# A change to a kernel

A Trainium2 kernel in raw Bass. Each change is traced through the code before it is run; then its result is given, and at the end why.

## The inputs

From the reference program:

~~~python
D_MODEL = 1024
BATCH = 1
SEQ = 256
DEPTH = 2
DEC_BATCH = 8
DEC_SEQ = 4
PAST_LEN = 2048
PAGE_SIZE = 128
N_META = 16
CHUNK = 64
HA = 4
DK_A = 128
DV_A = 128
HB = 4
DK_B = 128
DV_B = 128
HC = 4
DK_C = 128
DV_C = 128
HD = 4
DK_D = 64
DV_D = 128
CONV_W = 4
GLA_RANK = 16
GLA_TAU = 16.0
D_FF = 2816
N_EXPERTS = 8
TOP_K = 2
MOE_FF = 1408
ROPE_BASE = 10000.0
LN_EPS = 1e-5
NORM_EPS = 1e-6
ALPHA = (2 * DEPTH) ** 0.25
BETA = (8 * DEPTH) ** -0.25
MIX0 = HA * DV_A + HB * DV_B
MIX1 = HC * DV_C + HD * DV_D
QKV_C = 2 * HC * DK_C + HC * DV_C
SPLITS0 = (HA * DK_A, HA * DK_A, HA * DV_A, HA * DV_A, HB * DK_B, HB * DK_B, HB * DV_B, HB * DV_B, HB, HB)
SPLITS1 = (QKV_C, HC * DV_C, HC, HC, HD * DK_D, HD * DK_D, HD * DV_D, HD * DV_D, GLA_RANK)
P0 = sum(SPLITS0)
P1 = sum(SPLITS1)
kernel_name = 'hybrid_retention_mlstm_gdn_gla_step'
~~~

The reference program's inputs, by name, type and shape:

~~~text
x_prompt: float32 [1, 256, 1024]
x_sample: float32 [8, 4, 1024]
state_ret: float32 [8, 4, 128, 128]
state_mlstm_c: float32 [8, 4, 128, 128]
state_mlstm_n: float32 [8, 4, 128]
state_mlstm_m: float32 [8, 4]
state_gdn: float32 [8, 4, 128, 128]
state_gdn_conv: float32 [8, 3, 1536]
state_gla: float32 [8, 4, 64, 128]
meta_tokens: float32 [16, 1024]
w_in0: float32 [1024, 4104]
ret_norm_g: float32 [512]
mlstm_gate_bias: float32 [8]
mlstm_norm_g: float32 [512]
w_out0: float32 [1024, 1024]
ln0_mix_g: float32 [1024]
ln0_mix_b: float32 [1024]
ffn0_w_gate: float32 [1024, 2816]
ffn0_w_up: float32 [1024, 2816]
ffn0_w_down: float32 [2816, 1024]
ln0_ffn_g: float32 [1024]
ln0_ffn_b: float32 [1024]
w_in1: float32 [1024, 3608]
gdn_conv_w: float32 [4, 1536]
gdn_a_log: float32 [4]
gdn_dt_bias: float32 [4]
gdn_norm_g: float32 [512]
gla_w_alpha: float32 [16, 256]
gla_b_alpha: float32 [256]
gla_norm_g: float32 [512]
w_out1: float32 [1024, 1024]
ln1_mix_g: float32 [1024]
ln1_mix_b: float32 [1024]
moe_w_router: float32 [1024, 8]
moe_b_router: float32 [8]
moe_w_gate: float32 [8, 1024, 1408]
moe_w_up: float32 [8, 1024, 1408]
moe_w_down: float32 [8, 1408, 1024]
ln1_ffn_g: float32 [1024]
ln1_ffn_b: float32 [1024]
~~~

## The kernel

This version passes the check below. Parts that the changes do not touch are left out, as marked.

~~~python
import math
from contextlib import ExitStack
import concourse.bass as bass
from concourse import mybir
D, KT = 1024, 8
NMETA, SEQ, NB, NS = 16, 256, 8, 4
TP, TS = NMETA + SEQ, NB * NS
T = TP + TS
TILES = [(0, 128), (128, 128), (256, T - 256)]
R2 = T - 256
PR2 = TP - 256
H = 4
HT = H * T
FT = 11
NE = 8
FE = 2
UN = FT + KT
UC = UN - FT + 1
# ... lines 19 to 43 left out
SLOT, MAIN, OVER = 128, 8, 4
NTILE = MAIN + OVER
MFF = 1408
UNIT = 2 * MFF
GUK, DNQ = 8, 4
UPE = GUK + DNQ
RAW, HIS = 5, 4
CM = dict(tri=(0, 128), iota=(128, 128), tid=(256, 3), thr=(259, 13), e128=(272, 8), d896=(280, 8), o4=(288, 4), urow=(292, 12), one8=(304, 8))
NM = 312
TILE_AT = list(range(NTILE))
SEQUENCE = [("g", 0), ("g", 1), ("d", 0)] + [x for i in range(2, NTILE) for x in (("g", i), ("d", i - 1))] + [("d", NTILE - 1)]
UNITS = [(kind, i, q) for kind, i in SEQUENCE for q in range(GUK if kind == "g" else DNQ)]
OWN = [TILE_AT[i] < MAIN for _, i, _ in UNITS]
FILLS = [sum(OWN[m] == OWN[n] for m in range(n % RAW, n + 1, RAW)) for n in range(len(UNITS))]
# ... lines 58 to 64 stand in the diff
    SBUF0 = -(-nc.sbuf_base // 32) * 32
    F32 = mybir.dt.float32
    ALU, ACT, AX = mybir.AluOpType, mybir.ActivationFunctionType, mybir.AxisListType
    MUL, ADD, SUB, MAX, MIN = ALU.mult, ALU.add, ALU.subtract, ALU.max, ALU.min
    EXP, LN, COPY, IDN, SQR, SILU, SIGM = ACT.Exp, ACT.Ln, ACT.Copy, ACT.Identity, ACT.Square, ACT.Silu, ACT.Sigmoid
# ... lines 70 to 88 left out
        "lo": [("a_", NU0), ("f0_", UN * FE + UC), ("q_", NU1), ("b_", 4)],
    }
    CHAINS = {
        "router_pe": [("x_log", 2), ("x_rank", 1), ("x_idx", 1)], "router_dve": [("x_lt", 1), ("x_lm", 1), ("x_mask", 1), ("x_hot", 1), ("x_index", 1), ("x_spread", 1)],
        "tok_act": [("r_vtok", 3), ("r_ktok", 3), ("m_tok", 6), ("g_tok_a", 3), ("l_tok", 6)],
# ... lines 94 to 104 stand in the diff
        "fill3": [("p_ld3", 128), ("q_ld3", 80), ("u_ld3", 16 * 20)], "fill4": [("p_ld4", 128), ("q_ld4", 80), ("u_ld4", 16 * 20)],
        "proj_pe": [("a_pe", 48), ("q_pe", NU1), ("b_pe", 8)], "proj_ev": [("a_ev", 40), ("q_ev", len(REST)), ("b_ev", 8)],
        "moe_consts": [("ld_l1", 64), ("ld_cm", 16)], "x_store": [("ld_x0", 16), ("st_x", 48)],
        "gather0": [("st_rp", 16), ("xg_ld0", 96)], "gather1": [("st_mp", 16), ("xg_ld1", 96)],
        "turn_pe": [("g_ot", 2), ("l_ot", 2)], "turn_act": [("g_otT", 2), ("l_otT", 2)], "seg_dve": [("g_wq", 4), ("l_wq", 4)],
# ... lines 110 to 123 left out
    def s(name):
        kind = WHERE.get(name, (name, 0))[0]
        if kind not in sems:
            sems[kind] = ctx.enter_context(nc.semaphore(kind))
        return sems[kind]
    def at(name, n):
        return s(name), n + WHERE.get(name, (name, 0))[1]
    with ctx:
# ... lines 132 to 138 left out
        def split(name, at_, shape):
            return nc.alloc_sbuf_tensor_at(name, shape, F32R, offset=SBUF0 + 4 * at_)
# ... lines 141 to 149 left out
        dring = sb("dring", [128, 4 * FT * 128])
# ... lines 151 to 159 left out
        xsplit = {n: [split(f"x_{n}_{part}", where[i], [128, KT, T]) for i, part in enumerate(("hi", "lo"))]
# ... lines 161 to 164 left out
        PS = ctx.enter_context(nc.psum_tensor("PS", [128, 8, 512], F32))
# ... lines 166 to 260 left out
        SOLVE = [("split", None, SDT, None, None),
# ... lines 262 to 321 left out
        xg = [[split(f"xg_{part}{b}", p_at + 1024 * (2 * b + i), [128, KT, SLOT]) for i, part in enumerate(("hi", "lo"))] for b in range(2)]
        hT_at = [hi_at[3] + UNIT, wr_at + UNIT]
        hT = [[split(f"ht_{part}{b}", hT_at[b] + MFF * i, [128, FT, SLOT]) for i, part in enumerate(("hi", "lo"))] for b in range(2)]
        xtok1 = carve(proj, 4864, 3072, 3, D)
        xgt_at = st_at + 2 * UNIT
        xgt = [nc.alloc_sbuf_tensor_at(f"xg_tok{b}", [128, D], F32, offset=SBUF0 + 4 * (xgt_at + D * b)) for b in range(2)]
        sact, hrow = zf[:, 0:MFF], mixf[:, 0:MFF]
        orow = [zf[:, MFF:MFF + D], mixf[:, MFF:MFF + D]]
        PSf = PS[:].rearrange("p a b -> p (a b)")
        lnrow = xT[:].rearrange("p a b -> p (a b)")[:, 0:2 * D].rearrange("p (a b) -> p a b", a=2)
        both = [nc.alloc_sbuf_tensor_at(f"both{i}", [128, 2, D], F32, offset=SBUF0 + 4 * at_) for i, at_ in enumerate((p_at, p_at + 2 * D, xgt_at))]
# ... lines 333 to 342 left out
        GPIECES = [(512 * b, min(512, UNIT - 512 * b)) for b in range(6)]
        def dpieces(q):
            at_, end = UNIT * q, UNIT * (q + 1)
# ... lines 346 to 364 left out
        groups = [(I["w_out1"], c) for c in (0, 512)]
# ... lines 366 to 375 left out
        def _(sp):
# ... lines 377 to 380 left out
            def unit1(n):
                if n >= PRAW:
                    sp.wait_ge(*at("q_pe", n - PRAW + 1))
                sp.dma_start(praw[n % PRAW][:], I["w_second"][n]).then_inc(s(f"q_ld{n % PRAW}"), 16)
            def unit0(n):
                if n >= PRAW:
                    sp.wait_ge(*unit0_done(n - PRAW))
                sp.dma_start(praw[n % PRAW][:], I["w_first"][n]).then_inc(s(f"p_ld{n % PRAW}"), 16)
            sp.dma_start(xT[:, 0:4, :], I["x_cols"][:, 0:4, :]).then_inc(s("ld_x0"), 16)
            unit0(0)
            sp.dma_start(xT[:, 4:8, :], I["x_cols"][:, 4:8, :]).then_inc(s("ld_x1"), 16)
            unit0(1)
            unit0(2)
            sp.dma_start(wsm[0], I["w_gates0"]).then_inc(s("ld_wsm"), 16)
            unit0(3)
            unit0(4)
            sp.dma_start(gates0[0:4, :], I["gate_cols"][:, 0:2]).then_inc(s("ld_r"), 16)
            sp.dma_start(m0[0:4, 0:8], I["m_rows"]).then_inc(s("ld_r"), 16)
            sp.dma_start(r4[0:4, :], I["c_rows"]).then_inc(s("ld_r"), 16)
            sp.dma_start(vec[:, 0:NVEC + NCONV], I["vec_cols"]).then_inc(s("ld_r"), 16)
            sp.dma_start(nT[:, 0:32], I["n_cols"]).then_inc(s("ld_r"), 16)
            sp.dma_start(cst[:, 0:N0], I["c_layer0"]).then_inc(s("ld_c0"), 16)
            sp.dma_start(cc[:], I["c_common"]).then_inc(s("ld_cc"), 16)
            for n in range(PRAW, NU0):
                if n == 35:
                    sp.wait_ge(*at("xlo", 3))
                    sp.dma_start(xT[:], I["x_cols"]).then_inc(s("ld_x2"), 16)
                unit0(n)
                if n == 8:
                    sp.dma_start(stA[:], I["state_ret"].rearrange("b h d e -> d (b h) e")).then_inc(s("ld_stA"), 16)
                if n == 31:
                    sp.wait_ge(*at("m_att", 4))
                    sp.dma_start(stB[:], I["state_mlstm_c"].rearrange("b h d e -> d (b h) e")).then_inc(s("ld_stB"), 16)
# ... lines 414 to 419 left out
            def ffn_half(e, is_last):
# ... lines 421 to 431 left out
                for q in range(2, 4):
                    sp.wait_ge(*at("f0_lo", e * UN + (UC + FT + 2 * q - 2)))
# ... lines 434 to 442 left out
            for n in range(NU1):
                if n in (0, 4):
                    sp.wait_ge(*at("f0_lo", UC + UN * (FE - 1) + FT - 1 + n // 4))
# ... lines 446 to 472 left out
        def _(pe):
            mm = PEE.matmul
            def tr(out, in_, n):
                return PEE.transpose(out, in_, ident[0:n, 0:n])
# ... lines 477 to 579 left out
            def warm(n, bank=7):
                for _ in range(n):
                    mm(PS[:, bank, :], ident, cc[:], start=True, stop=True)
# ... lines 583 to 599 left out
            def ffn():
# ... lines 601 to 603 left out
                def half(e, is_last):
# ... lines 605 to 614 left out
                    for d in range(KT):
                        pe.wait_ge(*at("f0_lo", e * UN + (UC + FT + d + 1)))
                        pe.wait_ge(*at("f0_down_ev", e * KT + d + 1))
                        for j in range(FT):
                            if d == 0 and j >= FT - 2:
                                pe.wait_ge(*at("f0_hid_ev", e * FT + j + 2))
# ... lines 621 to 628 left out
            def rotate(half):
                pe.wait_ge(*at("ld_c0", 16))
                pe.wait_ge(*at("a_ev", 4 + 4 * half))
# ... lines 632 to 819 left out
            def solve(k):
                for i in range(3):
# ... lines 822 to 824 left out
                    what, out, lhs, rhs, _ = SOLVE[k]
# ... lines 826 to 837 left out
            for n in range(NU1):
# ... lines 839 to 854 left out
                if n == 6:
                    pe.wait_ge(*at("g_sqn", 1))
                    pe.wait_ge(*at("g_eq", 1))
                    pe.wait_ge(*at("g_dx", 4))
# ... lines 859 to 861 left out
                if n == 9:
                    pe.wait_ge(*at("g_l2a", 1))
                    pe.wait_ge(*at("g_kb", 1))
                    for h in range(H):
                        for a, w in TILES:
                            last = mm(PS[0:w, h, a:a + w], P[:, 4 + h, a:a + w], kb[:, h, a:a + w], start=True, stop=True)
                        last.then_inc(s("g_aa"), 1)
# ... lines 869 to 876 left out
                if n == 11:
                    pe.wait_ge(*at("g_tok_d", 1))
                    tokens(4, 2, 4).then_inc(s("g_kt"), 1)
                if n in (13, 14):
                    pe.wait_ge(*at("g_sqn", 2))
                    pe.wait_ge(*[at("g_tok_d", 3), at("g_l2a", 2)][n - 13])
# ... lines 883 to 897 left out
                if n == 20:
                    pe.wait_ge(*at("g_tok_d", 4))
# ... lines 900 to 902 left out
            pe.wait_ge(*at("g_tok_d", 6))
# ... lines 904 to 906 left out
            for i, (a, n) in enumerate(TILES):
                for h in range(H):
                    last = mm(PS[:, i, n * h:n * h + n], rhsk[0:n, i, 128 * h:128 * h + 128], SRT[0:n, h, a:a + n], start=True, stop=True)
                last.then_inc(s("g_w"), 1)
            for i, (a, n) in enumerate(TILES):
# ... lines 912 to 914 left out
                if i > 0:
                    pe.wait_ge(*at("g_s", i))
                    pe.wait_ge(*at("g_wev", 3))
# ... lines 918 to 927 left out
                if i < 2:
                    warm(3, 4)
                    pe.wait_ge(*at("g_ua", i + 1))
# ... lines 931 to 934 left out
                    last.then_inc(s("g_spe"), 1)
                    warm(i + 1, 4)
            pe.wait_ge(*at("g_wev", 3))
# ... lines 938 to 944 left out
            pe.wait_ge(*at("g_ua", 3))
# ... lines 946 to 1048 left out
            for half in range(2):
                pe.wait_ge(*at("n1m_x", half + 1))
                for k in range(4 * half, 4 * half + 4):
                    mm(PS[0:NE, 5, 0:T], wrt[:, k, :], xT[:, k, :], start=k == 0, stop=False)
            mm(PS[0:NE, 5, 0:T], brt[0:1, :], ones[0:1, 0:1].to_broadcast([1, T]), start=False, stop=True).then_inc(s("x_log"), 1)
            for i, (a, n) in enumerate(TILES):
                for half in range(2):
                    b = (2 * i + half) % 5
                    if b == 0 and i:
                        pe.wait_ge(*at("x_tok", 1))
                    for k in range(4):
                        last = tr(PS[0:n, b, 128 * k:128 * k + 128], xT[:, 4 * half + k, a:a + n], 128)
                    if half or i == 2:
                        last.then_inc(s("x_tp"), 1)
                if i == 0:
                    pe.wait_ge(*at("x_lt", 1))
                    for j, (c, r) in enumerate(TILES):
                        last = tr(PS[0:r, 6, 8 * j:8 * j + 8], lgT[:, c:c + r], NE)
# ... lines 1067 to 1073 left out
            warm(4)
            pe.wait_ge(*at("x_hot", 1))
            for j in range(6):
                r = 128 if j < 4 else R2
                last = mm(PS[:, 6, 0:NTILE], hot[0:r, j, :], named[0:r, j // 2, j % 2, :], start=j == 0, stop=j == 5)
            last.then_inc(s("x_idx"), 1)
            def turn_spread():
                warm(1)
                pe.wait_ge(*at("x_spread", 1))
                for i, (a, n) in enumerate(TILES):
# ... lines 1084 to 1109 stand in the diff
                            mm(PSf[:, a:a + w], x_lo, w_hi[:, a:a + w], start=False, stop=False)
                        pe.wait_ge(*at("u_lo", n + 1))
                        for a, w in pieces:
                            last = mm(PSf[:, a:a + w], x_hi, w_lo[:, a:a + w], start=False, stop=k == GUK - 1)
                        if pieces[0][0] == 0 and k == GUK - 1:
# ... lines 1115 to 1126 stand in the diff
                for j, a, d, w in dpieces(q):
                    o = PSf[:, 3072 + d:3072 + d + w]
                    mm(o, h[0][:, j, :], w_hi[:, a:a + w], start=j == 0, stop=False)
                    mm(o, h[1][:, j, :], w_hi[:, a:a + w], start=False, stop=False)
                pe.wait_ge(*at("u_lo", n + 1))
                for j, a, d, w in dpieces(q):
                    last = mm(PSf[:, 3072 + d:3072 + d + w], h[0][:, j, :], w_lo[:, a:a + w], start=False, stop=j == FT - 1)
# ... lines 1134 to 1144 stand in the diff
                    down(i - 1, q)
                turn_hidden(i)
                if i + 1 < NTILE:
                    turn_tokens(i + 1)
                for q in range(2, DNQ):
                    down(i - 1, q)
            for q in range(DNQ):
                down(NTILE - 1, q)
            def sum_mm(i, start):
                a, n = TILES[i]
                pe.wait_ge(*at("y_sum", i + 1))
                for half in range(2):
                    last = mm(PS[0:n, 2 * i + half, :], ident[0:n, 0:n], xtok1[0:n, i, 512 * half:512 * half + 512], start=start, stop=not start)
                return last
            def last_mm(i, start):
                a, n = TILES[i]
                for half in range(2):
                    if i == 0:
                        pe.wait_ge(*at("o_last", half + 1))
                    last = mm(PS[0:n, 2 * i + half, :], spreadT[:, a:a + n], orow[(NTILE - 1) % 2][:, 512 * half:512 * half + 512], start=start, stop=not start)
# ... lines 1165 to 1172 left out
        def _(act):
# ... lines 1174 to 1184 left out
            def x_hi(where, chunk, src, ready):
                act.wait_ge(*ready)
                k = slice(4 * chunk, 4 * chunk + 4)
                A(xsplit[where][0][:, k, :], src[:, k, :], COPY).then_inc(s("xhi"), 1)
            def proj_hi(i):
# ... lines 1190 to 1193 left out
                A(proj_parts(i, 0), raw_proj(g, i % 2), COPY).then_inc(s("b_hi"), 1)
            def unit0_hi(n):
# ... lines 1196 to 1198 left out
                A(phi[n % PHI][:], praw[n % PRAW][:], COPY).then_inc(s("a_hi"), 1)
            def unit1_hi(n):
# ... lines 1201 to 1203 left out
                A(phi[n % PHI][:], praw[n % PRAW][:], COPY).then_inc(s("q_hi"), 1)
# ... lines 1205 to 1211 left out
            def o_ev(h, bank):
                act.wait_ge(*at("r_o", h + 1))
                A(xT[:, h, :], PS[:, bank, 0:T], COPY).then_inc(s("r_oev"), 1)
            def carry(h, bank):
                act.wait_ge(*at("m_eb", h + 1))
                A(ebc[:, h, :], PS[:, bank, 0:344], COPY).then_inc(s("m_ebc"), 1)
# ... lines 1218 to 1223 left out
            def m_tok(n_, bank):
# ... lines 1225 to 1227 left out
                A(dst[0:n, i, :], PS[0:n, bank, :], COPY).then_inc(s("m_tok"), 1)
# ... lines 1229 to 1232 left out
            for n in range(32):
# ... lines 1234 to 1248 left out
                if n == 13:
                    for i in range(3):
                        act.wait_ge(*at("r_vt", i + 1))
                        A(vtok[0:TILES[i][1], i, :], PS[0:TILES[i][1], 3 + i, :], COPY).then_inc(s("r_vtok"), 1)
                if n == 15:
                    for i in range(3):
                        act.wait_ge(*at("r_kt", i + 1))
                        A(ktok[0:TILES[i][1], i, :], PS[0:TILES[i][1], i, :], COPY).then_inc(s("r_ktok"), 1)
# ... lines 1257 to 1266 left out
                if n == 29:
                    act.wait_ge(*at("r_state_pe", 4))
                    A(pst[:], PS[:, 0, :].rearrange("p (a b) -> p a b", a=4), COPY).then_inc(s("r_pst"), 1)
# ... lines 1270 to 1297 left out
            A(pst[:], PS[:, 5, :].rearrange("p (a b) -> p a b", a=4), COPY).then_inc(s("m_pst"), 1)
            def layer_norm(p, scaled, where=None, gain=None, squared=lambda: None):
# ... lines 1300 to 1315 left out
                if scaled:
                    act.wait_ge(*at(p + "x", 2))
                    act.wait_ge(*at("xhi", 6))
                    A(zT[:], xT[:], COPY, scale=ALPHA).then_inc(s(p + "z"), 1)
            def hidden_hi(p, e, j, free):
                act.wait_ge(*at(p + f"w{j // 2 % 2}", e * 96 + 32 * (j // 4 + 1)))
                act.wait_ge(*free)
                A(gu_parts(j, 0), raw_gu(e, j), COPY).then_inc(s(p + "hi"), 1)
# ... lines 1324 to 1326 left out
            def ffn():
                p = "f0_"
                def half(e, is_last):
                    for n in range(2, UN):
                        if n < FT:
                            hidden_hi(p, e, n, at(p + "hid_pe", e * FT + n))
                        else:
                            d = n - FT
                            act.wait_ge(*at(p + f"d{d // 2 % 2}", e * 32 + 16 * (d // 4 + 1)))
                            if d == 1:
                                act.wait_ge(*at(p + "hid_pe", e * FT + FT))
                            elif d >= 2:
                                act.wait_ge(*at(p + "down_pe", e * KT + d))
                            A(down_parts(d, 0), raw_down(d), COPY).then_inc(s(p + "hi"), 1)
                        j = n - 2
                        if j < FT:
                            tables(SILUS)
                            act.wait_ge(*at(p + "hid_pe", e * FT + (j + 2)))
                            A(gact[:, j % 2, :], PS[:, 2 * (j % 2), 0:T], SILU).then_inc(s(p + "silu"), 1)
# ... lines 1346 to 1352 left out
            act.wait_ge(*at("f0_lo", UC + UN * (FE - 1) + FT))
# ... lines 1354 to 1362 left out
            def key_tokens(i):
                n = TILES[i][1]
                act.wait_ge(*at("g_kt", i + 1))
                A(ktg[0:n, i, :], PS[0:n, 4 + i % 2, :], COPY).then_inc(s("g_tok_a"), 1)
            for n in range(NU1):
# ... lines 1368 to 1393 left out
                if n == 9:
                    tables(LNEXP)
                    for h in range(H):
                        act.wait_ge(*at("g_dx", h + 1))
                        for i, (a, w) in enumerate(TILES):
                            last = A(decI[0:w, h, a:a + w], decI[0:w, h, a:a + w], EXP, bias=gcol[0:w, 2, i, h:h + 1])
                        last.then_inc(s("g_dec"), 1)
# ... lines 1401 to 1421 left out
                if n in CONVS:
# ... lines 1423 to 1427 left out
                    A(cins(j)[:, :, 3:7], smp(ps), COPY).then_inc(s("cin"), 1)
# ... lines 1429 to 1437 left out
                if n - 1 in CONVS:
                    conv_out(CONVS.index(n - 1))
            def turned(p, banks):
                for j in range(2):
                    act.wait_ge(*at(p + "ot", j + 1))
                    A(oT[0:R2, 256 * j:256 * j + 256], PS[0:R2, banks[j], 256 * j:256 * j + 256], COPY).then_inc(s(p + "otT"), 1)
            tables(LNEXP)
            for i, (a, n) in enumerate(TILES):
                act.wait_ge(*at("g_w", i + 1))
                A(kb[:, :, a:a + n], PS[:, i, 0:4 * n].rearrange("p (a b) -> p a b", a=4), COPY, scale=-1.0).then_inc(s("g_wev"), 1)
            act.wait_ge(*at("last", 12))
            for i, (a, n) in enumerate(TILES):
                act.wait_ge(*at("g_upe", i + 1))
                A(ug[0:n, i, :], PS[0:n, 3, :], COPY).then_inc(s("g_ua"), 1)
# ... lines 1452 to 1461 left out
            A(zT[:, 0:4, :], bank4(0), COPY).then_inc(s("g_oev"), 1)
# ... lines 1463 to 1467 left out
            for i, (a, n) in enumerate(TILES):
                act.wait_ge(*at("l_vt", i + 1))
                A(vtl[0:n, i, :], PS[0:n, i, :], COPY).then_inc(s("l_tok"), 1)
            act.wait_ge(*at("l_kt", 1))
            for i in range(3):
                n = TILES[i][1]
                A(ktl[0:n, i, :], PS[0:n, 3 + i // 2, 256 * (i % 2):256 * (i % 2) + 256], COPY).then_inc(s("l_tok"), 1)
            turned("l_", (3, 7))
            x_hi("out", 0, mix, at("g_out", 1))
            for h in range(H):
                act.wait_ge(*at("l_o", h + 1))
                A(zT[:, h, :], PS[:, h, 0:T], COPY).then_inc(s("l_oev"), 1)
# ... lines 1480 to 1484 left out
            proj_hi(3)
            def unit_hi(n):
                act.wait_ge(*at(f"u_ld{n % RAW}" if OWN[n] else f"u_ov{n % RAW}", 16 * FILLS[n]))
                if n >= HIS:
# ... lines 1489 to 1496 stand in the diff
                    act.wait_ge(*at("g_pe", i + 1))
                    A(sact, PSf[:, 0:MFF], SILU).then_inc(s("silu"), 1)
# ... lines 1499 to 1507 stand in the diff
                if m in D_END:
                    i = D_END.index(m)
                    act.wait_ge(*at("u_pe", m + 1))
                    if i >= 2:
                        act.wait_ge(*at(f"st_o{i % 2}", 16 * (i // 2)))
                    if i < NTILE - 1:
                        A(orow[i % 2].rearrange("p (a b) -> p a b", a=2), PS[:, 6:8, :], COPY).then_inc(s("o_ev"), 1)
                    else:
                        for half in range(2):
                            A(orow[i % 2][:, 512 * half:512 * half + 512], PS[:, 6 + half, :], COPY).then_inc(s("o_last"), 1)
# ... lines 1518 to 1523 left out
            for n_, (i, half, b) in enumerate([(0, None, 0), (1, None, 2), (2, 0, 4), (2, 1, 0)]):
                n = TILES[i][1]
                act.wait_ge(*at("x_tp", n_ + 1))
                if half is None:
                    A(xtok1[0:n, i, :].rearrange("p (a b) -> p a b", a=2), PS[0:n, b:b + 2, :], COPY).then_inc(s("x_tok"), 1)
                else:
                    A(xtok1[0:n, i, 512 * half:512 * half + 512], PS[0:n, b, :], COPY).then_inc(s("x_tok"), 1)
            act.wait_ge(*at("b_lo", 4))
            for n in range(2, HIS):
# ... lines 1533 to 1539 stand in the diff
                unit_hi(n)
            for m in range(len(UNITS) - HIS, len(UNITS)):
                after(m)
            for i, (a, n) in enumerate(TILES):
                act.wait_ge(*at("y_var", i + 1))
                A(rstd3[0:n, i:i + 1], norm2[0:n, i, 1:2], ACT.Sqrt, bias=LN_EPS).then_inc(s("y_rstd"), 1)
        @block.gpsimd
        def _(pool):
# ... lines 1548 to 1587 left out
            pool.dma_start(cst[:, 0:N1], I["c_layer1"]).then_inc(s("ld_l1"), 16)
            pool.dma_start(gates0[0:4, :], I["gate_cols"][:, 2:4]).then_inc(s("ld_l1"), 16)
            pool.dma_start(wsm[1], I["w_gates1"]).then_inc(s("ld_l1"), 16)
            pool.dma_start(walpha, I["gla_w_alpha"]).then_inc(s("ld_l1"), 16)
# ... lines 1592 to 1595 left out
            pool.dma_start(r4b[0:4, :], I["c_rows"][:, 2 * T:3 * T]).then_inc(s("ld_gdn"), 16)
            pool.dma_start(convT, I["conv_cols"]).then_inc(s("ld_gdn"), 16)
# ... lines 1598 to 1600 left out
                G.tensor_copy(lastT[:, m, 3:27].rearrange("p (b t) -> p b t", b=NB), cins(j)[:, :, 4:7]).then_inc(s("last"), 1)
# ... lines 1602 to 1604 left out
            pool.dma_start(stA[:], I["state_gdn"].rearrange("b h d e -> d (b h) e")).then_inc(s("ld_gdn"), 16)
# ... lines 1606 to 1611 left out
            for r in range(2):
                pool.dma_start(stG[64 * r:64 * r + 64], I["state_gla"][:, r::2].rearrange("b p d e -> d b p e")).then_inc(s("ld_stG"), 16)
# ... lines 1614 to 1637 left out
            pool.dma_start(wrt, I["moe_w_router"].rearrange("(k p) n -> p k n", p=128)).then_inc(s("ld_router"), 16)
            pool.dma_start(brt[0:1, :], I["moe_b_router"].rearrange("(a n) -> a n", a=1)).then_inc(s("ld_router"), 16)
            pool.dma_start(cm, I["c_moe"]).then_inc(s("ld_cm"), 16)
# ... lines 1641 to 1643 left out
            def gather_tokens(i):
                e = TILE_AT[i]
                pool.indirect_dma_start(xgt[i % 2][:], None, x_rows, bass.IndirectOffsetOnAxis(ap=pick[:, e:e + 1], axis=0)).then_inc(s(f"xg_ld{i % 2}"), 16)
            def unit_load(n):
                kind, i, q = UNITS[n]
                if OWN[n]:
                    return
                pool.wait_ge(*at("u_pe", n - RAW + 1))
                o, u = TILE_AT[i] - MAIN, (GUK if kind == "d" else 0) + q
# ... lines 1653 to 1662 stand in the diff
                    row = SLOT * TILE_AT[i]
                    pool.dma_start(o_rows[row:row + SLOT], orow[i % 2]).then_inc(s(f"st_o{i % 2}"), 16)
            pool.wait_ge(*at("x_index", 1))
# ... lines 1666 to 1676 stand in the diff
                unit_load(n)
            for m in range(len(UNITS) - RAW, len(UNITS)):
                after(m)
            for b in range(2):
                pool.wait_ge(*at(f"st_o{b}", 16 * (NTILE // 2 - b)))
            pool.wait_ge(*at("u_pe", G_END[NTILE - 1] + 1))
# ... lines 1683 to 1687 left out
        def _(dve):
# ... lines 1689 to 1694 left out
            def x_lo(where, chunk, src, n):
                dve.wait_ge(*at("xhi", n))
                k = slice(4 * chunk, 4 * chunk + 4)
                TT(xsplit[where][1][:, k, :], src[:, k, :], xsplit[where][0][:, k, :].bitcast(F32), SUB).then_inc(s("xlo"), 1)
            def proj_lo(i):
                dve.wait_ge(*at("b_hi", i + 1))
                TT(proj_parts(i, 1), raw_proj(i // 2, i % 2), proj_parts(i, 0).bitcast(F32), SUB).then_inc(s("b_lo"), 1)
            def unit1_lo(n):
                dve.wait_ge(*at("q_hi", n + 1))
                TT(plo[n % PRAW][:], praw[n % PRAW][:], phi[n % PHI][:].bitcast(F32), SUB).then_inc(s("q_lo"), 1)
            def unit0_lo(n):
                dve.wait_ge(*at("a_hi", n + 1))
                TT(plo[n % PRAW][:], praw[n % PRAW][:], phi[n % PHI][:].bitcast(F32), SUB).then_inc(s("a_lo"), 1)
# ... lines 1708 to 1720 left out
            def scan_rows():
                dve.wait_ge(*at("m_lse", 1))
                link(STT(f, f, 0.0, l_, MIN, SUB))
                link(V.tensor_tensor_scan(b_, r4[0:4, 0:T], f, 0.0, MUL, ADD))
                link(TT(a_, i_, b_, SUB))
# ... lines 1726 to 1729 left out
                STT(pk[:, 0:T], b_, -1.0, M, MUL, SUB)
                TT(pk[:, T:T + TS].rearrange("p (b t) -> p b t", b=NB), m0[0:4, 0:8].unsqueeze(2).to_broadcast([4, NB, NS]), smp(M), SUB)
# ... lines 1732 to 1752 left out
            def m_ex(h, b):
# ... lines 1754 to 1758 left out
                TT(wm[0:R2, h, A2:ATT], mask[0:R2, A2:ATT], PS[0:R2, b, 256:T], SUB).then_inc(s("m_ex"), 1)
# ... lines 1760 to 1778 left out
            def norm(p, dst, gate0, gain, rms=False, prepare=lambda: None):
                if not rms:
                    dve.wait_ge(*at(p + "mean", 1))
                    TT(zT[:, 0:4, :], zT[:, 0:4, :], bank4(0), SUB).then_inc(s(p + "cent"), 1)
# ... lines 1783 to 1809 left out
            for n in range(32):
# ... lines 1811 to 1850 left out
                if n == 23:
                    dve.wait_ge(*at("r_mean", 1))
                    TT(xT[:, 0:4, :], xT[:, 0:4, :], bank4(0), SUB).then_inc(s("r_cent"), 1)
# ... lines 1854 to 1892 left out
            TT(zT[:, 0:4, :], zT[:, 0:4, :], bank4(0), SUB).then_inc(s("m_cent"), 1)
# ... lines 1894 to 1923 left out
            def layer_norm(p, gain, prepare=lambda: None, where=None, n=0):
                dve.wait_ge(*at(p + "mean", 1))
                for c in range(4):
                    z = zT[:, 2 * c:2 * c + 2, :]
                    TT(z, z, PS[:, LNB[p]:LNB[p] + 1, 0:T].to_broadcast([128, 2, T]), SUB).then_inc(s(p + "cent"), 1)
# ... lines 1929 to 1944 left out
            def hidden_lo(p, e, j):
                dve.wait_ge(*at(p + "hi", e * UN + (j + 1)))
                TT(gu_parts(j, 1), raw_gu(e, j), gu_parts(j, 0).bitcast(F32), SUB).then_inc(s(p + "lo"), 1)
# ... lines 1948 to 1954 left out
            def ffn():
                p = "f0_"
                def hidden(e, j):
                    dve.wait_ge(*at(p + "silu", e * FT + (j + 1)))
# ... lines 1959 to 1961 left out
                    dve.wait_ge(*at(p + "gu", e * FT + (j + 1)))
                    TT(hsplit[1][:, j, :], hraw[:, j % 2, :], hsplit[0][:, j, :].bitcast(F32), SUB).then_inc(s(p + "hid_ev"), 1)
# ... lines 1964 to 1966 left out
                def half(e, is_last):
                    for n in range(2, UN):
                        if n < FT:
                            hidden_lo(p, e, n)
                        else:
                            dve.wait_ge(*at(p + "hi", e * UN + (n + 1)))
                            d = n - FT
                            TT(down_parts(d, 1), raw_down(d), down_parts(d, 0).bitcast(F32), SUB).then_inc(s(p + "lo"), 1)
# ... lines 1975 to 1994 left out
            def g_rows(part):
# ... lines 1996 to 2003 left out
                if part == 1:
# ... lines 2005 to 2016 left out
                    TT(smp(GROW[5]), smp(gc)[:, :, NS - 1:NS].to_broadcast([4, NB, NS]), smp(gc), SUB).then_inc(s("g_gc"), 1)
# ... lines 2018 to 2052 left out
            def key_tokens(i):
                dve.wait_ge(*at("g_tok_a", i + 1))
                scaled_tokens(rhsk, i, 4 + i % 2, 1).then_inc(s("g_tok_d"), 1)
            def value_tokens(i):
                dve.wait_ge(*at("g_vt", i + 1))
                scaled_tokens(rhsv, i, 4 + i % 2, 0).then_inc(s("g_tok_d"), 1)
# ... lines 2059 to 2064 left out
            def solve(k):
                for i in range(3):
# ... lines 2067 to 2069 left out
                    what, out, lhs, rhs, _ = SOLVE[k]
# ... lines 2071 to 2073 left out
                    if what == "split":
                        TT(tile(SD, i), ps, tmask("same8", i), MUL)
                        link(TT(tile(SDT, i), tile(SDT, i), tmask("same8", i), MUL))
                        TT(tile(SO, i), ps, tile(SD, i), SUB).then_inc(s("sv_ev"), 1)
# ... lines 2078 to 2086 left out
            for n in range(NU1):
# ... lines 2088 to 2101 left out
                if n == 5:
                    beta(0)
                    dve.wait_ge(*at("g_eq", 1))
                    for h in range(H):
                        TT(decI[:, h, 0:256], PS[:, h, 0:256], incl[:, 0:256], ADD)
                        TT(decI[0:R2, h, 256:T], PS[0:R2, h, 256:T], incl[0:R2, 256:T], ADD).then_inc(s("g_dx"), 1)
                if n == 6:
                    beta(1)
                if n == 10:
                    dve.wait_ge(*at("g_aa", 4))
                    dve.wait_ge(*at("g_dec", 4))
# ... lines 2113 to 2168 left out
            for i in range(3):
                dve.wait_ge(*at("g_upe", i + 1))
                dve.wait_ge(*at("g_ua", i + 1))
                scaled_tokens(rhsk, i, 3, 3).then_inc(s("g_ue"), 1)
                if i == 0:
                    dve.wait_ge(*at("g_spe", 1))
                    CP(sg[:, 0], PS[:, 5, :].rearrange("p (a b) -> p a b", a=4)).then_inc(s("g_s"), 1)
                    dve.wait_ge(*at("g_wev", 3))
# ... lines 2177 to 2180 left out
                if i == 1:
                    dve.wait_ge(*at("g_spe", 2))
                    for h in range(H):
                        last = STT(sg[:, 1, h, :], sg[:, 0, h, :], dbc[:, h, 1:2], PS[:, 5, 128 * h:128 * h + 128], MUL, ADD)
                    last.then_inc(s("g_s"), 1)
# ... lines 2186 to 2239 left out
            def unit_lo(n):
                dve.wait_ge(*at("u_hi", n + 1))
                TT(ulo[n % RAW][:], uraw[n % RAW][:], uhi[n % HIS][:].bitcast(F32), SUB).then_inc(s("u_lo"), 1)
# ... lines 2243 to 2252 left out
            TT(lt, lt, st3[:, :, 0:1].to_broadcast([128, 3, NE]), SUB).then_inc(s("x_lm"), 1)
# ... lines 2254 to 2280 left out
            link(TT(jump, upto, over, SUB))
# ... lines 2282 to 2288 left out
            link(TT(pair[:, :, 0], pair[:, :, 0], pair[:, :, 1], SUB))
            pairs = pair.rearrange("p a b -> p (a b)")
            TT(mine, taken, pair[:, :, 1:2].to_broadcast([128, 3, NE]), ALU.is_equal)
            link(TT(reach, pairs.unsqueeze(2).to_broadcast([128, 6, NTILE + 1]), mconst("thr").unsqueeze(1).to_broadcast([128, 6, NTILE + 1]), ALU.is_ge))
            TT(intile, reach[:, :, 0:NTILE], reach[:, :, 1:NTILE + 1], SUB)
            link(V.tensor_reduce(tile_no.rearrange("p a b -> p (a b)"), reach, AX.X, ADD))
            link(STT(column, tile_no, -float(SLOT), pair, MUL, ADD))
            TT(named, intile.rearrange("p (a b) n -> p a b n", a=3), mconst("tid").unsqueeze(2).unsqueeze(3).to_broadcast([128, 3, 2, NTILE]), MUL)
# ... lines 2297 to 2303 left out
            link(TT(gate, gate, mine, SUB))
# ... lines 2305 to 2309 left out
            link(TT(late6, weight, gate6, SUB))
            dve.wait_ge(*at("x_idx", 1))
            CP(pick[:], PS[:, 6, 0:NTILE]).then_inc(s("x_index"), 1)
            for i in range(3):
                link(TSC(spread[:, i, :], hot[:, 2 * i, :], late6[:, i, 0:1], None, MUL))
# ... lines 2315 to 2322 stand in the diff
                    dve.wait_ge(*at("silu", i + 1))
# ... lines 2324 to 2340 stand in the diff
                after(m)
            dve.wait_ge(*at("x_alpha", 1))
            dve.wait_ge(*at("ld_ln", 16))
            def sum_rows(i):
# ... lines 2345 to 2358 left out
            def gain_rows(i):
                n = TILES[i][1]
                z = xtok1[0:n, i, :].rearrange("p (a b) -> p a b", a=2)
                g, b = (lnrow[0:n, r, :].rearrange("p (a b) -> p a b", a=2) for r in range(2))
                dve.wait_ge(*at("y_var", i + 1))
                STT(z, total(i), norm2[0:n, i, 0:1], g, SUB, MUL)
# ... lines 2365 to 2405 left out
    for (a, n), (lo, hi), at in zip(TILES, ((0, TP), (128, TP), (256, T)), (0, A1, A2)):
# ... lines 2407 to 2465 left out
def kernel(**inputs):
# ... lines 2467 to 2487 left out
    for at, col, n in ((0, 2048, 4), (32, 2052, 4), (64, 3592, 16)):
# ... lines 2489 to 2497 left out
    I = {n: nc.dram_tensor("in_" + n, a.shape, mybir.dt.float32, kind="ExternalInput").ap() for n, a in arrays.items()}
# ... lines 2499 to 2508 left out
~~~

## The check

Each version is built for the chip and then run in the instruction-level simulator with its race detector on. The run must end, and the outputs must be finite and agree with the reference within bounds. A version can fail by a data race, a semaphore race, a deadlock, NaN or inf, wrong values, a read of memory that it has not written, or a refusal by the build. The simulator fills memory that was never written with NaN and refuses most reads of bytes that still belong to an earlier tile.

## Change 1, to the kernel above

~~~diff
--- before.py
+++ after.py
@@ -58,7 +58,9 @@
 FIRST = {(kind, i): UNITS.index((kind, i, 0)) for kind, i in SEQUENCE}
 G_END = [FIRST["g", i] + GUK - 1 for i in range(NTILE)]
 D_END = [FIRST["d", i] + DNQ - 1 for i in range(NTILE)]
-TURN = [G_END[0]] + [G_END[i] + 2 for i in range(1, NTILE)]
+TURN = [G_END[i] + 2 for i in range(NTILE)]
+TOKENS1 = FIRST["g", 0] + 2
+HIDDEN0 = [(FIRST["g", 1] + 1, 0, 8), (FIRST["g", 1] + 4, 8, FT)]
 LNEXP, SILUS, SIGMS, SQRTS = "natural_log_exp_and_others", "silu_and_others", "sigmoid_and_others", "sqrt_and_others"
 AFTER = {"n0m_": "silu_and_others", "n0f_": "sigmoid_and_others"}
 def build(nc, I, O):
@@ -94,11 +96,11 @@
         "oev_act": [("r_oev", 4), ("g_oev", 1), ("l_oev", 4)],
         "late_load": [("ld_stG", 32), ("ld_router", 32)],
         "rows_exp": [("m_exp", 1), ("g_eg", 1)],
-        "gates_pe": [("g_aa", 4), ("g_pe", NTILE)], "tokens_pe": [("g_w", 3), ("xg_tp", NTILE)], "hidden_pe": [("g_spe", 2), ("ht_tp", NTILE)],
+        "gates_pe": [("g_aa", 4), ("g_pe", NTILE)], "tokens_pe": [("g_w", 3), ("xg_tp", NTILE + 1)], "hidden_pe": [("g_spe", 2), ("ht_tp", NTILE + 1)],
         "rows_pe": [("g_upe", 3), ("x_tp", 4), ("x_spreadT", 1), ("y_pe", 3)],
-        "silu_act": [("g_wev", 3), ("silu", NTILE)], "tokens_act": [("g_ua", 3), ("xg_hi", NTILE)], "hidden_act": [("g_dec", 4), ("ht_hi", NTILE)],
+        "silu_act": [("g_wev", 3), ("silu", NTILE)], "tokens_act": [("g_ua", 3), ("xg_hi", NTILE + 1)], "hidden_act": [("g_dec", 4), ("ht_hi", NTILE + 1)],
         "out_act": [("g_l2r", 2), ("o_ev", NTILE - 1), ("o_last", 2)], "rows_act": [("g_l2a", 3), ("x_tok", 4), ("x_last", 1)],
-        "hidden_dve": [("g_dx", 4), ("h_ev", NTILE)], "tokens_lo": [("g_s", 2), ("xg_lo", NTILE)], "hidden_lo": [("g_tok_d", 6), ("ht_lo", NTILE)],
+        "hidden_dve": [("g_dx", 4), ("h_ev", NTILE)], "tokens_lo": [("g_s", 2), ("xg_lo", NTILE + 1)], "hidden_lo": [("g_tok_d", 6), ("ht_lo", NTILE + 1)],
         "stat_dve": [("g_ue", 3), ("y_sum", 3)], "gain_dve": [("l_sc", 2), ("y_end", 3)],
         "scale_pool": [("ropec", 2), ("x_alpha", 1)],
         "fill0": [("p_ld0", 128), ("q_ld0", 96), ("u_ld0", 16 * 20)], "fill1": [("p_ld1", 128), ("q_ld1", 96), ("u_ld1", 16 * 20)], "fill2": [("p_ld2", 128), ("q_ld2", 96), ("u_ld2", 16 * 20)],
@@ -1084,26 +1086,44 @@
                     last = tr(PS[:, 7, a:a + n], spread[0:n, i, :], n)
                 last.then_inc(s("x_spreadT"), 1)
                 warm(2, 6)
-            def turn_tokens(i):
+            def turn_tokens(i, ks=range(KT)):
+                at_ = 3072 if i < 2 else 1536
                 pe.wait_ge(*at(f"xg_ld{i % 2}", 16 * (i // 2 + 1)))
-                for k in range(KT):
-                    last = tr(PSf[:, 1536 + 128 * k:1664 + 128 * k], xgt[i % 2][:, 128 * k:128 * k + 128], 128)
+                for k in ks:
+                    last = tr(PSf[:, at_ + 128 * k:at_ + 128 * k + 128], xgt[i % 2][:, 128 * k:128 * k + 128], 128)
                 last.then_inc(s("xg_tp"), 1)
             def turn_hidden(i):
                 pe.wait_ge(*at("h_ev", i + 1))
                 for j in range(FT):
                     last = tr(PSf[:, 128 * j:128 * j + 128], hrow[:, 128 * j:128 * j + 128], 128)
                 last.then_inc(s("ht_tp"), 1)
+            def turn_hidden0(part):
+                _, j0, j1 = HIDDEN0[part]
+                if part:
+                    pe.wait_ge(*at("ht_lo", part))
+                for j in range(j0, j1):
+                    last = tr(PSf[:, 3072 + 128 * (j - j0):3200 + 128 * (j - j0)], hrow[:, 128 * j:128 * j + 128], 128)
+                last.then_inc(s("ht_tp"), 1)
             def gate_up(i):
-                pe.wait_ge(*at("xg_lo", i + 1))
-                if i:
-                    pe.wait_ge(*at("ht_lo", i))
+                if i == 0:
+                    pe.wait_ge(*at("xg_lo", 1))
+                if i >= 1:
+                    pe.wait_ge(*at("xg_lo", i + 2))
+                if i >= 2:
+                    pe.wait_ge(*at("ht_lo", i + 1))
                 for k in range(GUK):
                     n = FIRST["g", i] + k
                     w_hi, w_lo = uhi[n % HIS], ulo[n % RAW]
                     x_hi, x_lo = xg[i % 2][0][:, k, :], xg[i % 2][1][:, k, :]
+                    groups = [GPIECES]
+                    if k == GUK - 1:
+                        groups = [GPIECES[0:3], GPIECES[3:6]]
+                    if (i, k) == (1, 0):
+                        groups = [GPIECES[0:2], GPIECES[2:6]]
                     pe.wait_ge(*at("u_hi", n + 1))
-                    for pieces in ([GPIECES] if k < GUK - 1 else [GPIECES[0:3], GPIECES[3:6]]):
+                    for pieces in groups:
+                        if (i, k) == (1, 0):
+                            pe.wait_ge(*(at("silu", 1) if pieces[0][0] == 0 else at("h_ev", 1)))
                         for a, w in pieces:
                             mm(PSf[:, a:a + w], x_hi, w_hi[:, a:a + w], start=k == 0, stop=False)
                         for a, w in pieces:
@@ -1115,12 +1135,18 @@
                             last.then_inc(s("g_pe"), 1)
                     if k < GUK - 1:
                         last.then_inc(s("u_pe"), 1)
+                        if n == TOKENS1:
+                            pe.wait_ge(*at("xg_lo", 2))
+                            turn_tokens(1)
+                        for part in range(2):
+                            if n == HIDDEN0[part][0]:
+                                turn_hidden0(part)
                 last.then_inc(s("u_pe"), 1)
             def down(i, q):
                 n = FIRST["d", i] + q
                 w_hi, w_lo, h = uhi[n % HIS], ulo[n % RAW], hT[i % 2]
                 if q == 0:
-                    pe.wait_ge(*at("ht_lo", i + 1))
+                    pe.wait_ge(*at("ht_lo", i + 2))
                     if i:
                         pe.wait_ge(*at("o_ev", i))
                 pe.wait_ge(*at("u_hi", n + 1))
@@ -1134,11 +1160,13 @@
                 last.then_inc(s("u_pe"), 1)
             pe.wait_ge(*at("x_tok", 4))
             turn_spread()
-            turn_tokens(0)
             pe.wait_ge(*at("x_last", 1))
+            turn_tokens(0, range(4))
+            turn_tokens(0, range(4, KT))
+            warm(1, 5)
             gate_up(0)
-            turn_hidden(0)
-            turn_tokens(1)
+            pe.wait_ge(*at("xg_lo", 3))
+            warm(2, 6)
             for i in range(1, NTILE):
                 gate_up(i)
                 for q in range(2):
@@ -1489,8 +1517,16 @@
                     act.wait_ge(*at("u_pe", n - HIS + 1))
                 A(uhi[n % HIS][:], uraw[n % RAW][:], COPY).then_inc(s("u_hi"), 1)
             def tokens_hi(i):
-                act.wait_ge(*at("xg_tp", i + 1))
-                A(xg[i % 2][0][:], PSf[:, 1536:2560].rearrange("p (k n) -> p k n", k=KT), COPY).then_inc(s("xg_hi"), 1)
+                at_ = 3072 if i < 2 else 1536
+                act.wait_ge(*at("xg_tp", i + 2))
+                A(xg[i % 2][0][:], PSf[:, at_:at_ + 1024].rearrange("p (k n) -> p k n", k=KT), COPY).then_inc(s("xg_hi"), 1)
+            def tokens0_hi(half):
+                act.wait_ge(*at("xg_tp", half + 1))
+                A(xg[0][0][:, 4 * half:4 * half + 4, :], PSf[:, 3072 + 512 * half:3584 + 512 * half].rearrange("p (k n) -> p k n", k=4), COPY).then_inc(s("xg_hi"), 1)
+            def hidden0_hi(part):
+                _, j0, j1 = HIDDEN0[part]
+                act.wait_ge(*at("ht_tp", part + 1))
+                A(hT[0][0][:, j0:j1, :], PSf[:, 3072:3072 + 128 * (j1 - j0)].rearrange("p (k n) -> p k n", k=j1 - j0), COPY).then_inc(s("ht_hi"), 1)
             def gate(m):
                 if m in G_END:
                     i = G_END.index(m)
@@ -1499,9 +1535,14 @@
                     if i == NTILE - 1:
                         tables(SQRTS)
             def after(m):
-                if m in TURN:
+                if m == TOKENS1:
+                    tokens_hi(1)
+                for part in range(2):
+                    if m == HIDDEN0[part][0]:
+                        hidden0_hi(part)
+                if m in TURN[1:]:
                     i = TURN.index(m)
-                    act.wait_ge(*at("ht_tp", i + 1))
+                    act.wait_ge(*at("ht_tp", i + 2))
                     A(hT[i % 2][0][:], PSf[:, 0:MFF].rearrange("p (k n) -> p k n", k=FT), COPY).then_inc(s("ht_hi"), 1)
                     if i + 1 < NTILE:
                         tokens_hi(i + 1)
@@ -1533,7 +1574,8 @@
                 unit_hi(n)
             act.wait_ge(*at("x_spreadT", 1))
             A(spreadT, PS[:, 7, 0:T], COPY).then_inc(s("x_last"), 1)
-            tokens_hi(0)
+            for half in range(2):
+                tokens0_hi(half)
             for n in range(HIS, len(UNITS)):
                 gate(n - HIS + 1)
                 after(n - HIS)
@@ -1653,10 +1695,15 @@
                 pool.indirect_dma_start(uraw[n % RAW][:], None, w_rows, bass.IndirectOffsetOnAxis(ap=wpick[:, o, u:u + 1], axis=0),
                                         bounds_check=NE * UPE * 128 - 1, oob_is_err=False).then_inc(s(f"u_ov{n % RAW}"), 16)
             def after(m):
-                if m in TURN and TURN.index(m) + 3 < NTILE:
+                if m == TOKENS1:
+                    pool.wait_ge(*at("xg_tp", 3))
+                    gather_tokens(3)
+                if m in TURN[1:] and TURN.index(m) + 3 < NTILE:
                     i = TURN.index(m)
-                    pool.wait_ge(*at("xg_tp", i + 2))
+                    pool.wait_ge(*at("xg_tp", i + 3))
                     gather_tokens(i + 3)
+                if m == D_END[2]:
+                    pool.dma_start(lnrow, I["ln_rows"].rearrange("p (a b) -> p a b", a=2)).then_inc(s("ld_ln"), 16)
                 if m in D_END and D_END.index(m) < NTILE - 1:
                     i = D_END.index(m)
                     pool.wait_ge(*at("o_ev", i + 1))
@@ -1666,11 +1713,10 @@
             pool.wait_ge(*at("st_x", 48))
             for i in range(2):
                 gather_tokens(i)
-            pool.dma_start(lnrow, I["ln_rows"].rearrange("p (a b) -> p a b", a=2)).then_inc(s("ld_ln"), 16)
             for i, (a, n) in enumerate(TILES):
                 last = G.tensor_scalar(xtok1[0:n, i, :], xtok1[0:n, i, :], ALPHA, None, MUL)
             last.then_inc(s("x_alpha"), 1)
-            pool.wait_ge(*at("xg_tp", 1))
+            pool.wait_ge(*at("xg_tp", 2))
             gather_tokens(2)
             for n in range(RAW, len(UNITS)):
                 after(n - RAW)
@@ -2315,8 +2361,19 @@
                 last = STT(spread[:, i, :], hot[:, 2 * i + 1, :], late6[:, i, 1:2], spread[:, i, :], MUL, ADD)
             last.then_inc(s("x_spread"), 1)
             def tokens_lo(i):
-                dve.wait_ge(*at("xg_hi", i + 1))
-                TT(xg[i % 2][1][:], PSf[:, 1536:2560].rearrange("p (k n) -> p k n", k=KT), xg[i % 2][0][:].bitcast(F32), SUB).then_inc(s("xg_lo"), 1)
+                at_ = 3072 if i < 2 else 1536
+                dve.wait_ge(*at("xg_hi", i + 2))
+                TT(xg[i % 2][1][:], PSf[:, at_:at_ + 1024].rearrange("p (k n) -> p k n", k=KT), xg[i % 2][0][:].bitcast(F32), SUB).then_inc(s("xg_lo"), 1)
+            def tokens0_lo(half):
+                dve.wait_ge(*at("xg_hi", half + 1))
+                ks = slice(4 * half, 4 * half + 4)
+                TT(xg[0][1][:, ks, :], PSf[:, 3072 + 512 * half:3584 + 512 * half].rearrange("p (k n) -> p k n", k=4), xg[0][0][:, ks, :].bitcast(F32),
+                   SUB).then_inc(s("xg_lo"), 1)
+            def hidden0_lo(part):
+                _, j0, j1 = HIDDEN0[part]
+                dve.wait_ge(*at("ht_hi", part + 1))
+                TT(hT[0][1][:, j0:j1, :], PSf[:, 3072:3072 + 128 * (j1 - j0)].rearrange("p (k n) -> p k n", k=j1 - j0), hT[0][0][:, j0:j1, :].bitcast(F32),
+                   SUB).then_inc(s("ht_lo"), 1)
             def inner(m):
                 if m in G_END:
                     i = G_END.index(m)
@@ -2324,17 +2381,26 @@
                     dve.wait_ge(*at("u_pe", m + 1))
                     TT(hrow, sact, PSf[:, MFF:2 * MFF], MUL).then_inc(s("h_ev"), 1)
             def after(m):
-                if m in TURN:
+                if m == TOKENS1:
+                    tokens_lo(1)
+                for part in range(2):
+                    if m == HIDDEN0[part][0]:
+                        hidden0_lo(part)
+                if m in TURN[1:]:
                     i = TURN.index(m)
-                    dve.wait_ge(*at("ht_hi", i + 1))
+                    dve.wait_ge(*at("ht_hi", i + 2))
                     TT(hT[i % 2][1][:], PSf[:, 0:MFF].rearrange("p (k n) -> p k n", k=FT), hT[i % 2][0][:].bitcast(F32), SUB).then_inc(s("ht_lo"), 1)
                     if i + 1 < NTILE:
                         tokens_lo(i + 1)
             for n in range(2, HIS):
                 unit_lo(n)
-            tokens_lo(0)
+            for half in range(2):
+                tokens0_lo(half)
             for n in range(HIS, len(UNITS)):
-                inner(n - HIS + 1)
+                if n - HIS + 2 == G_END[0]:
+                    inner(G_END[0])
+                if n - HIS + 1 > G_END[0]:
+                    inner(n - HIS + 1)
                 after(n - HIS)
                 unit_lo(n)
             for m in range(len(UNITS) - HIS, len(UNITS)):
~~~

### Trace

1. The diff, hunk by hunk.
- Constants: `TURN[0]` becomes 9; `TOKENS1` = 2; `HIDDEN0` = (9, 0, 8) and (12, 8, 11).
- Chains: totals of xg_tp, ht_tp, xg_hi, ht_hi, xg_lo and ht_lo go to 13.
- PE: tokens 0 and 1 turn into PSf 3072.. (banks 6, 7), tile 0 in two halves; hidden 0 turns in two parts into the same banks. `gate_up` gets new waits and splits unit 8; `down` waits ht_lo `i + 2`. x_last moves ahead of token 0; warms go to banks 5 and 6.
- ACT: `tokens0_hi`, `hidden0_hi`, shifted counts.
- Pool: gather 3 at m = 2, counts shifted, `lnrow` load moved to `D_END[2]`.
- DVE: `tokens0_lo`, `hidden0_lo`; `inner(7)` runs one trip earlier.

2. Unit numbers. g0 is 0-7, g1 8-15, d0 16-19, g2 20-27, d1 28-31, g3 32-39, d2 40-43. TURN is 9, 17, 29, ... `TURN[1:]` drops only the 9. `TOKENS1`, 9 and 12 have k = 2, 1 and 4, so all fall in the `if k < GUK - 1` branch.

3. Counts. xg_tp, xg_hi and xg_lo: tile 0 gives 1 and 2, tile 1 gives 3, tile i gives i + 2, and tile 11 gives 13. ht_*: hidden 0 gives 1 and 2, and tile i gives i + 2, ending at 13. Both agree with `NTILE + 1`. `gate_up(2)` waits xg_lo 4 (tile 2) and ht_lo 3 (hidden 1); `down(1)` waits ht_lo 3; `down(11)` waits 13. Each matches.

4. Start of tile 0. Is bank 7 free for k = 4..7? The turned spread sits there; ACT copies it with `x_last`, and `pe.wait_ge(*at("x_last", 1))` now precedes both halves. Bank 6 held the x_idx result, read by DVE's `CP(pick[:], ...)`, which precedes x_spread on DVE; PE waited x_spread. ACT reads bank 6 after xg_tp 1 while PE writes bank 7; DVE then reads bank 6 while ACT reads bank 7. The PSUM rule of the Trainium skill is per bank and quadrant, so these are disjoint. `warm(1, 5)` writes bank 5, whose logits and rank counts DVE read before x_spread, which PE waited. No collision there.

5. `gate_up(0)` waits only xg_lo 1, yet k = 4..7 reads the second half of `xg[0]`. Does anything order that? After unit 2, `if n == TOKENS1: pe.wait_ge(*at("xg_lo", 2))` runs, and k = 3 still belongs to the first half. That same wait frees banks 6 and 7 for `turn_tokens(1)`. DVE reaches xg_lo 2 without any unit after 3, so no cycle forms.

6. Tile 1. ACT at n = 6 runs `after(2)`: it waits xg_tp 3 and reads 3072..4095. PE gives xg_tp 3 after unit 2, needing units 0-2 and xg_ld1 16. DVE at n = 6 waits xg_hi 3. Meanwhile PE runs units 3, 4 and 5 in banks 0-5; units 4 and 5 were split at n = 4 and 5. PE waits xg_lo 3 before `warm(2, 6)`, so the warm does not meet the reads. `xg[1]` is written earlier than before, but only once PE has finished the router transposes and unit 2; its words p_at + 2048..4095 do not reach the token rows at 4864 of `proj`.

7. DVE moves `inner(7)` to n = 9. It waits silu 1 and u_pe 8 before `unit_lo(9)`. Could that close a cycle? PE's units up to 7 need u_lo 8, given at n = 7. ACT issues silu 1 at n = 10; its earlier `unit_hi(9)` needs u_pe 6 only. Nothing before silu 1 needs u_lo 10. For n = 10 neither `if` fires, and from n = 11 `inner(n - 3)` starts at 8, so `inner(7)` runs once and `inner(15)` comes at n = 18. No cycle, no duplicate h_ev.

8. Unit 8. Pieces `[0:2]` cover banks 0 and 1 and wait silu 1; ACT read 0..1407 in banks 0-2, and DVE reads 1408..2815 in banks 2-5. Does a PE write meet that DVE read? Pieces `[2:6]` start at 1024 (bank 2) and wait h_ev 1, so bank 2 is held until DVE is done. The split leaves each bank one `start` piece, and unit 8 is not the last k, so it adds no g_pe. The u_hi 9 and u_lo 9 it needs come at n = 8, ahead of `inner(7)`.

9. Hidden 0. After unit 9, `turn_hidden0(0)` reads `hrow` with h_ev 1 already waited, and fills 3072..4095. ACT and DVE take it at n = 13, `after(9)`. PE's unit 12 needs u_hi 13 and u_lo 13, given at n = 12; part 1 then waits ht_lo 1, given at n = 13 with nothing owed by a later PE unit. Part 1 fills 3072..3455 in bank 6 and is read at n = 16. Units 13-15 have their splits from n = 13..15. `down(0, 0)` waits ht_lo 2, which protects bank 6 and completes all eleven blocks of `hT[0]`. `hrow` is rewritten by `inner(15)` after u_pe 16, past both turns. `sact` is rewritten after g_pe 2, which follows PE's wait of h_ev 1.

10. Does a transpose amid gate accumulation damage sums? It touches banks 6 and 7, while the open group is in banks 0-5. The Trainium skill's PSUM page confines `first_mm` clearing to the output's own bank, so the partial sums stay. Next, `turn_hidden(1)` and `turn_tokens(2)` write banks 0-4 after h_ev 2, as their readers need. Operands are legal: fp32 transposes, a Vector subtraction with one PSUM input, matching shapes [128, 4 or 8 or 3, 128].

11. Pool. Gather 2 waits xg_tp 2, both halves of `xgt[0]`. Gather 3 at n = 7 waits xg_tp 3, so `xgt[1]` is read and xg_ld1 was already seen at 16; no two increments are in flight together. At m = 17, i = 1, `at("xg_tp", i + 3)` = 4 is tile 2's turn, then gather 4. Pool's early trips have no load, since tiles 0-7 are owned. The `lnrow` load at m = 43 overwrites `xT`, last read by PE's x_tp transposes; DVE's wait for ld_ln is after the unit loop. Any chain holding ld_ln is in lines left out; the printed wait does not conflict.

12. Weighing. No count, bank or order came out wrong. The riskiest new access is unit 8's early write beside the hidden product, closed by `at("h_ev", 1)` for banks 2-5; next is k = 4..7 of tile 0, closed by the xg_lo 2 wait at unit 2. What remains is left-out lines (ld_ln's chain, aliases of `xT`). The forecast is a pass.

Verdict before the run: it passes the check (chance of passing: 88 in 100).

### Result

The version passed the check. It also gave the right result on a Trainium2 chip.

## Why change 1 passed

A near version failed with a data race:

~~~text
PsumBankConflict: PSUM bank conflict (core 0): PE WRITE(PS) and the earlier Activation READ(PS) both use PSUM bank 7, partitions 0-31, and nothing orders them: the earlier instruction is Activation instruction #389 and engine PE is only synchronized with Activation instructions through #388.
Prior Instruction I-9532 : ACT Activation wait:S[tokens_pe]>=5 out=[dt.float32r@xg_hi0_102_set+512:[[1024, 128], [1, 512]]] in=[dt.float32@PS_set+3584:[[4096, 128], [1, 512]], 0, 1, 0] func=ActivationFunctionType.Copy  update:S[tokens_act]++1
[cut]
~~~

From that version to this one:

~~~diff
--- before.py
+++ after.py
@@ -1121,6 +1121,4 @@
                     if (i, k) == (1, 0):
                         groups = [GPIECES[0:2], GPIECES[2:6]]
-                    if (i, k) == (0, 4):
-                        pe.wait_ge(*at("xg_lo", 2))
                     pe.wait_ge(*at("u_hi", n + 1))
                     for pieces in groups:
@@ -1139,4 +1137,5 @@
                         last.then_inc(s("u_pe"), 1)
                         if n == TOKENS1:
+                            pe.wait_ge(*at("xg_lo", 2))
                             turn_tokens(1)
                         for part in range(2):
~~~

The easiest place to break is banks 6 and 7 early in tile 0. The second half of token 0 sits at 3584..4095, bank 7, where `tokens0_hi(1)` and then `tokens0_lo(1)` read it, while `gate_up(0)` has waited only for `at("xg_lo", 1)`. After unit 2, `turn_tokens(1)` writes 3072..4095. `pe.wait_ge(*at("xg_lo", 2))`, just before that call, means that ACT and DVE have both finished bank 7. It also covers k = 4..7 of `xg[0]`, because unit 3 still reads the first half.

The near version had that wait at (0, 4), one unit after the turn. Its message shows the ACT read at `PS_set+3584` waiting for `tokens_pe` 5, which is 3 `g_w` increments plus `xg_tp` 2: the second half. PE was synchronized only through the preceding ACT instruction, which fits `xg_lo` 1. The message does not name the PE write's line, but the moved wait crosses only `turn_tokens(1)` and unit 3, and unit 3 writes banks 0-5, so the write is the k = 4..7 part of `turn_tokens(1)`.

The deciding rule is in the PSUM skill page and the message: two engines on one bank and quadrant must be ordered. The old kernel put tokens at 1536..2559 and made `gate_up(0)` wait for the whole tile's `xg_lo` before `turn_tokens(1)`.

The trace in hindsight. The forecast was right. Step 5 decided it: it found that the `xg_lo` 2 wait before `turn_tokens(1)` both orders k = 4..7 and "frees banks 6 and 7", the protection that the near version lacked at the turn. Step 12 ranked unit 8 above it, with this wait second.



The pass settles, for the simulator, the doubts on left-out lines: the `ld_ln` chain and aliases of `xT` in steps 11 and 12. Step 6's claim about `proj` and `p_at`, and step 4's on bank 5, also rested partly on left-out lines.

To carry over. When a transpose is moved into PSUM banks whose previous contents are drained in halves, check that the writing engine waits for the last half's last reader before the write itself, and not merely before the first matmul that uses that half.
